# A change to a kernel

A Trainium2 kernel in raw Bass. Each change is traced through the code before it is run; then its result is given, and at the end why.

## The inputs

From the reference program:

~~~python
D_MODEL = 1024
BATCH = 1
SEQ = 256
DEPTH = 1
EPS = 1e-6
CONV_WIDTH = 4
MIX_WIDTH = 2 * D_MODEL
ATT_HEAD_DIM = 64
ATT_WIDTH = MIX_WIDTH // 4
ATT_HEADS = ATT_WIDTH // ATT_HEAD_DIM
Q_BLOCK = 128
SSD_HEAD_DIM = 64
SSD_WIDTH = MIX_WIDTH // 2
SSD_HEADS = SSD_WIDTH // SSD_HEAD_DIM
SSD_GROUPS = 2
SSD_STATE = 128
SSD_CHUNK = 128
SSD_CONV_DIM = SSD_WIDTH + 2 * SSD_GROUPS * SSD_STATE
DT_MIN = 0.001
DT_MAX = 0.1
LRU_WIDTH = MIX_WIDTH // 4
LRU_BLOCKS = 8
LRU_BLOCK_DIM = LRU_WIDTH // LRU_BLOCKS
LRU_C = 8.0
IN_SIZES = (ATT_WIDTH, ATT_WIDTH, ATT_WIDTH, ATT_WIDTH, ATT_HEADS,
            SSD_WIDTH, SSD_CONV_DIM, SSD_HEADS,
            LRU_WIDTH, LRU_WIDTH)
D_IN = sum(IN_SIZES)
DEPTH_2 = 2
MIX_WIDTH_2 = D_MODEL // 2
RET_HEAD_DIM = 128
RET_HEADS = MIX_WIDTH_2 // RET_HEAD_DIM
RET_CHUNK = 128
ROPE_BASE = 10000.0
RWKV_HEAD_DIM = 64
RWKV_HEADS = MIX_WIDTH_2 // RWKV_HEAD_DIM
DECAY_LORA = 64
AAA_LORA = 64
GATE_LORA = 128
CONV_WIDTH_2 = 3
N_GROUPS = 4
def setup_inputs(seed=0):
    out = dict(first_inputs(seed))
    for name, value in second_inputs(seed + 1).items():
        if name != "x":
            out[name + "_2"] = value
    return out
def setup_inputs(seed=0):
    import zlib
    import numpy as np
    out = dict(_drawn_inputs(seed))
    spreads = {}
    factors = {'q_norm_g': 7.177,
     'k_norm_g': 8.0,
     'ssd_conv_b': 2.712,
     'lru_b_a': 8.0,
     'lru_b_x': 8.0,
     'norm1_g_2': 4.027,
     'norm2_g_2': 4.43,
     'final_norm_g_2': 25.321,
     'b_ada_2': 3.425,
     'b_gate_2': 8.0,
     'ret_gn_g_2': 31.384,
     'rwkv_w_lora_2': 2.986,
     'rwkv_k_k_2': 200.0,
     'rwkv_k_a_2': 5.444,
     'rwkv_gn_g_2': 200.0,
     'b_router_group_2': 31.305,
     'b_router_expert_2': 21.041,
     'rwkv_w0_2': 3.062}
    for name, (base, spread) in spreads.items():
        noise = np.random.default_rng([zlib.crc32(name.encode()), seed]).standard_normal(out[name].shape)
        drawn = base * np.exp(spread * noise) if base else spread * noise
        out[name] = jnp.asarray(drawn.astype(out[name].dtype))
    for name, factor in factors.items():
        out[name] = (out[name] * factor).astype(out[name].dtype)
    return out
~~~

## The kernel

This version passes the check below. Parts that the changes do not touch are left out, as marked.

~~~python
import math
from collections import namedtuple
from contextlib import ExitStack
import numpy as np
import concourse.bass as bass
from concourse import mybir
F32 = mybir.dt.float32
I32 = mybir.dt.int32
ALU = mybir.AluOpType
ACT = mybir.ActivationFunctionType
AX = mybir.AxisListType
P = 128
S = 256
NT = S // P
D = 1024
ND = D // P
EPS = 1e-6
LAYERS = 2
A_H, A_D = 8, 64
A_W = A_H * A_D
N_A = A_W // P
X_H, X_D, X_G = 16, 64, 2
# ... lines 23 to 43 left out
N_E, N_G, FF = 32, 4, 512
# ... lines 45 to 49 left out
CHUNK = 64
NC = S // CHUNK
LEVELS = (2, 4, 8, 16, 32)
SLOTS = 3
# ... lines 54 to 60 left out
def constants():
# ... lines 62 to 71 left out
    pair = lambda n: (r64 // (2 * n) == c64 // (2 * n)) & (r64 // n % 2 == 1) & (c64 // n % 2 == 0)
# ... lines 73 to 98 left out
    at, out = 0, {}
# ... lines 100 to 103 left out
def chain(eng, sem, past=0):
# ... lines 105 to 110 left out
class Core:
# ... lines 112 to 114 left out
    def sb(self, name, shape, dt=F32, ctx=None):
        self.tensors += 1
        return (ctx or self.ctx).enter_context(self.nc.sbuf_tensor(f"{name}_{self.tensors}", shape, dt))
    def const(self, name):
        at, n = self.columns[name]
        return self.consts[:, at:at + n]
    def clear(self, sems):
        self.nc.all_engine_barrier()
        numbers = [sem.num for sem in sems]
# ... lines 124 to 126 left out
        for sem in reversed(sems):
# ... lines 128 to 140 left out
ROW_F, ROWS = 32, P
# ... lines 142 to 144 left out
    at = [COL_XBC + X_W, COL_XBC, COL_XBC + 512, COL_ZX, COL_ZX + 512, COL_Q, COL_Q + A_W, COL_XL,
          COL_Q + 2 * A_W, COL_Q + 3 * A_W, COL_ZL]
# ... lines 147 to 156 left out
ADA_STEPS = {t: [("sum", g)] for g, t in enumerate(ADA_AT)}
ADA_STEPS |= {t + 1: [("turn", g)] for g, t in enumerate(ADA_AT)}
LATE_STEPS = [[], [], [("sum", 9)], [("turn", 9)]] + 8 * [[]] + [[("sum", 10)], [("turn", 10)]] + 4 * [[]] + [[("sum", 11)], [("turn", 11)]] + 4 * [[]]
ada_steps = lambda t: ADA_STEPS[t] if t in ADA_STEPS else []
FIRST_SIGNALS = (
    "x_loaded ident_loaded consts_loaded dtf_loaded norm_loaded c_loaded rows_loaded small_loaded later_loaded "
    "cleared rows_cleared dtf_cleared pads_cleared x_squared rstd_ln rstd_done diag_done gain_turned gain_copied u_turned u_left u_right "
    "c_done rows_turned rows_copied tile_done stored ada_step ada_summed ada_stored mods_turned mods_copied "
    "sp_neg sp_exp rate_exp sp_chain scans_done dec_exp dec_done dt_turned dt_copied ncs_done "
    "grow_turned grow_done cb_done cb_copied b_turned b_copied conv silu x_turned x_copied scaled_x "
    "state_done state_copied off_done off_added spread floored exps_done masked y_done y_stored "
    "z_silu gated squared summed ssd_ln ssd_rstd ssd_ready "
# ... lines 169 to 175 stand in the diff
    def __init__(self, k, sem):
        self.k, self.nc, self.sem = k, k.nc, sem
        self.made = self.taken = self.rows = 0
    def slab(self, s, cols):
        n = SLAB // cols
        return self.k.ring[:, s % SLOTS, :].rearrange("p (k c) -> p k c", k=n)
    def wait_slab(self, pe, s):
        pe.wait_ge(self.sem.ring_loaded[s % SLOTS], 16 * (s // SLOTS + 1))
    def fill(self, pe, tiles):
        k, nc, sem = self.k, self.nc, self.sem
# ... lines 186 to 208 left out
        k, nc, sem = self.k, self.nc, self.sem
# ... lines 210 to 224 left out
    def take_sums(self, act, steps):
        k, nc, sem = self.k, self.nc, self.sem
        for kind, g in steps:
            if kind == "turn":
                act.wait_ge(sem.mods_turned, g + 1)
                nc.scalar.activation(k.mods[:, 8 * g:8 * g + 8].rearrange("p (i c) -> p c i", c=2),
                                     k.ps[:, 7, 0:8].rearrange("p (c i) -> p c i", i=4), ACT.Copy).then_inc(sem.mods_copied, 1)
            else:
                act.wait_ge(sem.ada_summed, g + 1)
                nc.scalar.activation(k.ada_rows[:, :], k.ps[:, 7, 0:256], ACT.Copy).then_inc(sem.ada_stored, 1)
    def scale(self, dve, rows):
        k, nc, sem = self.k, self.nc, self.sem
# ... lines 237 to 253 left out
    def store(self, act, tiles):
        k, nc, sem = self.k, self.nc, self.sem
        while self.taken < tiles:
# ... lines 257 to 280 left out
            nc.scalar.activation(out, src, ACT.Copy).then_inc(sem.stored, 1)
            self.taken += 1
def first_loads(k, f, block):
    nc, io, sem = k.nc, k.io, f.sem
    slabs = first_slabs(k)
    @block.sync
    def _(sp):
        def slab(s):
            if SLOTS <= s < RING_SLABS + SLOTS:
                sp.wait_ge(sem.tile_done, FIRST_LAST[s - SLOTS] + 1)
            elif s >= SLOTS:
                sp.wait_ge(sem.out_used, s - SLOTS - RING_SLABS + 1)
            n, c = slabs[s].shape[1:]
            sp.dma_start(k.ring[:, s % SLOTS, :].rearrange("p (k c) -> p k c", k=n), slabs[s]).then_inc(sem.ring_loaded[s % SLOTS], 16)
# ... lines 295 to 303 left out
        for dst, src in f.small_loads:
            sp.dma_start(dst, src).then_inc(sem.small_loaded, 16)
        for dst, src in f.row_loads:
            sp.dma_start(dst, src).then_inc(sem.rows_loaded, 16)
        sp.dma_start(k.pos[:, :], io["positions_2"][0].rearrange("(o s) -> o s", o=1).broadcast_to([P, S])).then_inc(sem.rows_loaded, 16)
        for t in range(N_FIRST):
# ... lines 310 to 312 left out
            if t == 17:
                for dst, src in f.later_loads:
                    sp.dma_start(dst, src).then_inc(sem.later_loaded, 16)
# ... lines 316 to 321 stand in the diff
    row = lambda name: tile_rows(io[name][0])
    taps = lambda name: io[name][0].rearrange("i (r c) -> (i r) c", c=P)
    parts = [("ssd_w", TAPS * N_C, taps("ssd_conv_w")), ("ssd_b", N_C, row("ssd_conv_b")), ("ssd_g", N_X, row("ssd_norm_g")),
# ... lines 325 to 327 left out
    at, cols, loads = ND, {"norm": k.cols[:, 0:ND]}, []
    for name, r, src in parts:
        cols[name] = k.cols[:, at:at + r]
        for c in range(0, P, src.shape[1]):
            loads.append((k.rows[at:at + r, c:c + src.shape[1]], src))
# ... lines 333 to 360 left out
    early = [(k.row_p[0:X_H, 0:1], "ssd_dt_bias"), (k.row_p[ROW_F:ROW_F + A_H, 0:1], "forget_b"),
# ... lines 362 to 370 left out
    f.n_row_loads, f.n_later_loads = len(loads) + 1, len(later)
def first_norm(k, f, block):
    nc, io, sem = k.nc, k.io, f.sem
    gain = k.cols[:, 0:ND]
    @block.scalar
    def _(act):
# ... lines 377 to 391 left out
        nc.scalar.activation(k.x_rstd[:, :], k.x_rstd[:, :], ACT.Ln, bias=k.eps[:, 0:1], scale=1.0 / D).then_inc(sem.rstd_ln, 1)
        act.wait_ge(sem.rstd_ln, 1)
        nc.scalar.activation(k.x_rstd[:, :], k.x_rstd[:, :], ACT.Exp, scale=-0.5).then_inc(sem.rstd_done, 1)
        act.wait_ge(sem.gain_copied, 1)
        for j in range(1, ND, 2):
            act.wait_ge(sem.u_turned, j + 1)
            nc.scalar.activation(k.u_in[:, j, :], k.ps[:, j, 0:S], ACT.Copy, scale=gain[:, j:j + 1]).then_inc(sem.u_right, 1)
    @block.tensor
    def _(pe):
        pe.wait_ge(sem.ident_loaded, 16)
        pe.wait_ge(sem.norm_loaded, 16)
        nc.tensor.transpose(k.ps[:, 7, 0:ND], k.rows[0:ND, :], k.const("ident")[0:ND, 0:ND]).then_inc(sem.gain_turned, 1)
# ... lines 404 to 411 left out
    def _(dve):
        dve.wait_ge(sem.gain_turned, 1)
        nc.vector.tensor_copy(gain, k.ps[:, 7, 0:ND]).then_inc(sem.gain_copied, 1)
        dve.wait_ge(sem.rstd_done, 1)
# ... lines 416 to 422 left out
def rotation_tables(k, f, dve):
    nc, sem = k.nc, f.sem
# ... lines 425 to 429 left out
    step = chain(dve, sem.pos_chain)
# ... lines 431 to 437 left out
        src = angle
# ... lines 439 to 443 left out
    dve.sem_inc(sem.reduced, 1)
def row_of(k, h, n=P):
    return k.const("ident")[0:ROWS, h:h + 1].broadcast_to([ROWS, n])
def ssd_inputs(k, f, block):
    nc, sem, cols = k.nc, f.sem, f.cols
# ... lines 449 to 451 left out
    def _(pe):
# ... lines 453 to 456 left out
        nc.tensor.transpose(k.ps[:, 2, 0:n], k.rows[0:n, :], k.const("ident")[0:n, 0:n]).then_inc(sem.rows_turned, 1)
# ... lines 458 to 461 left out
        for i, src in enumerate((k.sp_rows[0:32, 0:P], k.sp_rows[0:32, P:S], k.dec_rows[0:32, :], k.cs_rows[0:32, 0:P],
                                 k.cs_rows[0:32, P:S])):
# ... lines 464 to 482 left out
        for b in range(2):
# ... lines 484 to 494 left out
            ins.then_inc(sem.x_turned, 1)
    @block.scalar
    def _(act):
        f.store(act, 1)
        act.wait_ge(sem.sp_neg, 1)
        nc.scalar.activation(k.soft[0:ROW_F + A_H, 1, :], k.soft[0:ROW_F + A_H, 1, :], ACT.Exp).then_inc(sem.sp_exp, 1)
        act.wait_ge(sem.small_loaded, 64)
        nc.scalar.activation(k.row_p[0:X_H, 3:4], k.row_p[0:X_H, 3:4], ACT.Exp).then_inc(sem.rate_exp, 1)
# ... lines 503 to 508 left out
        nc.scalar.activation(k.lru_small[:, 1, :], k.lru_small[:, 1, :], ACT.Exp).then_inc(sem.lru_exp, 1)
# ... lines 510 to 515 left out
        act.wait_ge(sem.reduced, 1)
# ... lines 517 to 524 left out
    def _(dve):
# ... lines 526 to 529 left out
        sp = k.sp_rows[rows, :]
# ... lines 531 to 583 left out
        for b in range(2):
            dve.wait_ge(sem.x_turned, b + 1)
# ... lines 586 to 590 left out
def ssd_scan(k, f, block):
    nc, sem, cols = k.nc, f.sem, f.cols
# ... lines 593 to 595 left out
    square, rstd = k.ssd_square, k.ssd_rstd
    @block.tensor
    def _(pe):
# ... lines 599 to 633 left out
        for g in range(X_G):
            f.fill(pe, (24, 26)[g])
            pe.wait_ge(sem.squared, g + 1)
# ... lines 637 to 640 left out
    def _(act):
        f.store(act, 15)
        nc.scalar.preload_act_table_set("natural_log_exp_and_others")
        act.wait_ge(sem.x_turned, 2)
# ... lines 645 to 648 left out
        nc.scalar.activation(k.state[:, :, :], k.ps[:, 2:4, :], ACT.Copy).then_inc(sem.state_copied, 1)
# ... lines 650 to 663 left out
        for g in range(X_G):
            act.wait_ge(sem.gated, g + 1)
            nc.scalar.activation(square[:, g, :, :], z[:, 4 * g:4 * g + 4, :], ACT.Square).then_inc(sem.squared, 1)
            f.store(act, (24, 26)[g])
        nc.scalar.preload_act_table_set("natural_log_exp_and_others")
        for g in range(X_G):
            act.wait_ge(sem.summed, g + 1)
            nc.scalar.activation(rstd[:, g, :], k.ps[:, (4, 6)[g], 0:S], ACT.Ln, bias=k.eps[:, 0:1]).then_inc(sem.ssd_ln, 1)
            act.wait_ge(sem.ssd_ln, g + 1)
            nc.scalar.activation(rstd[:, g, :], rstd[:, g, :], ACT.Exp, scale=-0.5).then_inc(sem.ssd_rstd, 1)
    @block.vector
    def _(dve):
# ... lines 676 to 691 left out
        for r in range(N_X):
# ... lines 693 to 695 left out
            pair = k.cb[:, r // 4 * NT:r // 4 * NT + NT, :].rearrange("p (o c) l -> p o c l", o=1).broadcast_to([P, 2, NT, P])
            nc.vector.tensor_tensor(lm[:, r % 2, :, :, :], lm[:, r % 2, :, :, :], pair, ALU.mult).then_inc(sem.masked, 1)
# ... lines 698 to 715 left out
def attention(k, f, block):
    nc, sem, cols = k.nc, f.sem, f.cols
# ... lines 718 to 782 left out
    def _(act):
        f.store(act, T_XL)
        act.wait_ge(sem.stored, T_XL)
        for n, src in enumerate((kk, q)):
            nc.scalar.activation(k.qk_square[:, n, :], flat(src), ACT.Square).then_inc(sem.qk_squared, 1)
            f.store(act, (30, 32)[n])
        for n in range(2):
            act.wait_ge(sem.qk_summed, n + 1)
            sq = k.qk_square[:, n, :]
            nc.scalar.activation(sq.rearrange("p (b s) -> p b s", b=2), k.ps[:, 2 + 2 * n:4 + 2 * n, :], ACT.Ln,
                                 bias=k.eps[:, 0:1]).then_inc(sem.qk_ln, 1)
            act.wait_ge(sem.qk_ln, n + 1)
            nc.scalar.activation(sq, sq, ACT.Exp, scale=-0.5).then_inc(sem.qk_rstd, 1)
        f.store(act, T_V)
        for j in range(N_A + 2):
# ... lines 798 to 803 left out
            if 1 <= j <= N_A:
# ... lines 805 to 807 left out
                nc.scalar.activation(probs_t[:, (j - 1) % 2, 1, :], k.ps[:, 5, 0:3 * P], ACT.Copy).then_inc(sem.copied_right, 1)
# ... lines 809 to 843 left out
    nc, sem, cols = k.nc, f.sem, f.cols
# ... lines 845 to 857 left out
def modulation_turned(k, f, pe):
    nc, sem = k.nc, f.sem
    pe.wait_ge(sem.later_loaded, 16 * f.n_later_loads)
    pe.wait_ge(sem.sigmoids, 4)
    for g, n in enumerate(f.layer_rows):
        ins = nc.tensor.transpose(k.ps[:, 1, g * P:g * P + n], k.layer_rows[0:n, g, :], k.const("ident")[0:n, 0:n])
    ins.then_inc(sem.layer_rows_turned, 1)
def modulation(k, f, dve):
    nc, sem = k.nc, f.sem
    step = chain(dve, sem.mod_chain)
    dve.wait_ge(sem.layer_rows_turned, 1)
    for g, n in enumerate(f.layer_rows):
        ins = nc.vector.tensor_copy(k.layer_cols[:, g * P:g * P + n], k.ps[:, 1, g * P:g * P + n])
    step(ins)
    dve.wait_ge(sem.mods_copied, N_ADA)
    for l, cols in enumerate(k.cols_2):
# ... lines 874 to 876 left out
        for n, name in enumerate(("norm1", "norm2")):
            scale = mod[:, (3 * n + 1) * ND:(3 * n + 2) * ND]
            ins = nc.vector.scalar_tensor_tensor(scale, scale, 1.0, cols[name], ALU.add, ALU.mult)
    step(ins)
def lru_and_out(k, f, block):
    nc, io, sem, cols = k.nc, k.io, f.sem, f.cols
    r, gate, a, t, xc, z = k.lru_r, k.lru_gate, k.lru_a, k.lru_t, k.lru_xc, k.z_lru
    mix = k.mix
    gate_bank = (0, 0, 1, 1, 2, 2, 0, 0)
# ... lines 886 to 891 stand in the diff
        for n in range(2 * N_L):
            if n == 6:
                pe.wait_ge(sem.sigmoids, 2)
# ... lines 895 to 897 left out
            if n == 5:
                pe.wait_ge(sem.out_copied, N_A)
                for j in range(ND):
                    for half in range(NT):
                        nc.tensor.matmul(k.ps[:, 3 + j // 2, j % 2 * S + half * P:j % 2 * S + (half + 1) * P],
                                         k.x_tok[:, half, j * P:(j + 1) * P], k.const("ident"),
                                         start=j % 2 == 0 and half == 0, stop=False, skip_group_check=True)
        ready = {0: (sem.ssd_ready, 1), 2: (sem.att_ready, 1), 3: (sem.lru_ready, 1)}
        for n, row in enumerate(OUT_ROWS):
# ... lines 907 to 910 left out
            for j in range(ND):
                for m in range(4):
                    ins = nc.tensor.matmul(k.ps[:, 3 + j // 2, j % 2 * S:(j % 2 + 1) * S], slab[:, m, j * P:(j + 1) * P],
                                           mix[:, 4 * row + m, :], start=False, stop=n == 3 and m == 3, skip_group_check=True)
                if n < 3:
# ... lines 916 to 925 stand in the diff
        act.wait_ge(sem.stored, N_FIRST)
        nc.scalar.activation(z[:, :, :], z[:, :, :], ACT.Silu).then_inc(sem.z_lru_silu, 1)
        nc.scalar.activation(k.z_att[:, :, :], k.z_att[:, :, :], ACT.Silu).then_inc(sem.z_att_silu, 1)
        for n in range(2 * N_L):
            act.wait_ge(sem.lru_gates, n // 2 + 1)
            dst, b = ((r, "lru_b_a"), (gate, "lru_b_x"))[n // N_L]
            ins = nc.scalar.activation(dst[:, n % N_L, :], gate_ps(n), ACT.Sigmoid, bias=cols[b][:, n % N_L:n % N_L + 1])
            if n == 1 or n == 3 or n == 7:
                ins.then_inc(sem.sigmoids, 2)
# ... lines 935 to 938 left out
        nc.scalar.activation(a[:, :, :], r[:, :, :], ACT.Exp, scale=-1.0).then_inc(sem.a_done, 1)
        act.wait_ge(sem.square_done, 1)
# ... lines 941 to 949 stand in the diff
        sp, e, w1, w2, rate = (k.lru_small[:, i, :] for i in range(5))
        dve.wait_ge(sem.lru_exp, 2)
# ... lines 952 to 954 left out
        f.scale(dve, 86)
# ... lines 956 to 958 left out
        dve.wait_ge(sem.sigmoids, 4)
# ... lines 960 to 962 left out
        dve.wait_ge(sem.sigmoids, 6)
        step(nc.vector.tensor_tensor(gate[:, :, :], gate[:, :, :], xc[:, :, :], ALU.mult))
        f.scale(dve, 91)
# ... lines 966 to 969 left out
        f.scale(dve, 96)
# ... lines 971 to 973 left out
        for j in range(N_L):
            ins = nc.vector.tensor_tensor_scan(r[:, j, :], a[:, j, :], gate[:, j, :], 0.0, ALU.mult, ALU.add)
# ... lines 976 to 984 stand in the diff
    def at(name, kb, shape, dt=F32):
        end[0] = max(end[0], kb + math.prod(shape) / 256)
# ... lines 987 to 992 stand in the diff
    k.first_const = lambda name: k.first_consts[:, pieces[name][0]:pieces[name][0] + pieces[name][1]]
    k.ada_rows, k.rows, k.cols = at("ada_rows", 57.5, [256]), at("rows", 58.5, [P]), at("cols", 59, [P])
    k.w_dtf, k.dtf = at("w_dtf", 59.5, [ND, ROW_F + A_H]), at("dt_and_f", 60.75, [S])
    k.sp_rows, k.cs_rows, k.dec_rows = at("softplus", 61.75, [S]), at("sums", 62.75, [S]), at("decay_rows", 63.75, [P])
# ... lines 997 to 1001 left out
    k.layer_rows, k.pos = at("layer_rows", 67.75, [LAYERS * 2, P]), at("positions", 117.25, [S], I32)
# ... lines 1003 to 1019 left out
    assert end[0] * 1024 <= RING_AT, end
    k.x_tok = k.x[:, :, :].rearrange("p j s -> p (j s)").rearrange("p (t d) -> p t d", t=NT)
# ... lines 1022 to 1027 stand in the diff
    f = First(k, FirstSignals(*one, ring, ada))
    with nc.Block() as block:
        first_params(k, f, block)
# ... lines 1031 to 1036 left out
    k.clear(one + ring)
# ... lines 1038 to 1055 left out
def mix_slabs_2(k, l):
    w_gate = k.io["w_gate_2"].rearrange("l (k p) c -> l p k c", p=P)
    w_branch = k.io["w_branch_2"].rearrange("l n (k p) c -> l n p k c", p=P)
    w_o = k.io["w_o_2"].rearrange("l (k p) c -> l p k c", p=P)
    slabs = in_slabs(k, l)
    for n in BRANCHES:
        slabs += [w_gate[l, :, :, n * D + i * 512:n * D + (i + 1) * 512] for i in range(2)]
        slabs += [w_branch[l, n]]
    return slabs + [w_o[l, :, :, i * 512:(i + 1) * 512] for i in range(2)]
# ... lines 1065 to 1085 left out
def turn(nc, k, out, src, half, by="ident_64"):
    return nc.tensor.matmul(out, src, k.const(by)[half, :], start=True, stop=True)
class Layer:
    def __init__(self, k, l, sems):
        self.k, self.l, self.nc = k, l, k.nc
        self.sem = sems
        self.past = Past(*(n * l for n in SIGNALS.values()))
# ... lines 1093 to 1096 left out
    def wait_slab(self, pe, i):
        n = self.l * N_MIX + i
        pe.wait_ge(self.k.mix_loaded[n % SLOTS], 16 * (n // SLOTS + 1))
# ... lines 1100 to 1159 left out
        at, place = 2 * P * l, {}
        for name, r, src in parts:
# ... lines 1162 to 1170 left out
def layer_loads(k, y, block):
    l, sem, past, io = y.l, y.sem, y.past, k.io
    slabs = mix_slabs_2(k, l)
    @block.sync
    def _(sp):
        def load(i):
            n = l * N_MIX + i
            kk, c = slabs[i].shape[1:]
            dst = k.ring[:, n % SLOTS, 0:kk * c].rearrange("p (k c) -> p k c", k=kk)
            sp.dma_start(dst, slabs[i]).then_inc(k.mix_loaded[n % SLOTS], 16)
# ... lines 1181 to 1192 left out
            slot = group_slot(k, g)[:, part * GROUP // 2:(part + 1) * GROUP // 2]
            arrived = sem.down_right if g % 3 == 2 and part else sem.group_loaded[(g + 1) % 2]
            sp.dma_start(slot, expert_rows(io, l, g // 3, g % 3, part)).then_inc(arrived[l], 16)
# ... lines 1196 to 1205 stand in the diff
        for i in range(SLOTS, N_MIX - 2):
            left(i - SLOTS)
            load(i)
# ... lines 1209 to 1214 left out
        for i in range(N_MIX - 2, N_MIX):
            left(i - SLOTS)
            load(i)
        for i in range(SLOTS):
            left(N_MIX - SLOTS + i)
            load_gate(1 + (N_MIX * (l + 1) + i) % SLOTS)
# ... lines 1221 to 1225 left out
                load_half(g, part)
def norm_in(k, y, block):
    nc, sem, past = k.nc, y.sem, y.past
# ... lines 1229 to 1263 stand in the diff
        mod = k.mod[:, l, 3 * ND:5 * ND]
        dve.tensor_tensor(k.spread_mod[:, l, :, :], mod_8, by_row(mod, ND), ALU.mult)
        ins = dve.tensor_tensor(k.w_shift[:, l, :, :], k.w_router[:, l, :, :], by_row(mod[:, 0:ND], N_G + N_E), ALU.mult)
    ins.then_inc(sem.shift_ready, 1)
    dve.wait_ge(sem.shift_ready, 1)
# ... lines 1269 to 1289 stand in the diff
    dve.tensor_copy(k.row_mod[:, :, :, :].rearrange("p l n j -> p (l n j)"), k.ps[:, 7, 128:128 + LAYERS * 2 * ND]
                    )
def keep_busy(k, pe, bank, n):
    for _ in range(n):
        pe.matmul(k.ps[:, bank, 0:S], k.const("mean_d"), k.consts[:, 0:S], start=True, stop=True)
def squares(k, y, act):
    sem, past = y.sem, y.past
    for i in range(ND // 2):
        js = slice(2 * i, 2 * i + 2)
        if y.l:
            act.wait_ge(sem.x_updated, past.x_updated - ND + 2 * i + 2)
        act.activation(k.h[:, js, :], k.x[:, js, :], ACT.Square).then_inc(sem.squared, 1)
def mean_of_squares(k, y, pe):
    sem, past = y.sem, y.past
    for j in range(ND):
        if j % 2 == 0:
            pe.wait_ge(sem.squared, past.squared + j // 2 + 1)
        ins = pe.matmul(k.ps[:, 2, 0:S], k.const("mean_d"), k.h[:, j, :], start=j == 0, stop=j == ND - 1)
    ins.then_inc(sem.mean_done, 1)
def rwkv_inputs(k, y, block):
    nc, sem, past, cols = k.nc, y.sem, y.past, k.cols_2[y.l]
# ... lines 1311 to 1357 left out
    def _(act):
# ... lines 1359 to 1379 left out
        nc.scalar.activation(e[:, :, :], kh[:, :, :], ACT.Square).then_inc(sem.kk_sq, 1)
        keep(6)
        act.wait_ge(sem.g_done, past.g_done + 1)
        nc.scalar.activation(k.rwkv_gate[:, :, :], two(4), ACT.Copy).then_inc(sem.g_stored, 1)
        keep(7)
        act.wait_ge(sem.kk_clamped, past.kk_clamped + 1)
        nc.scalar.activation(e[:, :, :], e[:, :, :], ACT.Ln).then_inc(sem.kk_ln, 1)
        act.wait_ge(sem.kk_ln, past.kk_ln + 1)
        nc.scalar.activation(e[:, :, :], e[:, :, :], ACT.Exp, scale=-0.5).then_inc(sem.kk_rstd, 1)
# ... lines 1389 to 1391 left out
        nc.scalar.activation(e[:, :, :], dm[:, :, :], ACT.Exp, scale=-LW_SCALE).then_inc(sem.exps, 1)
        keep(10)
        act.wait_ge(sem.used, past.used + 2)
        nc.scalar.activation(e[:, :, :], dm[:, :, :], ACT.Exp, scale=LW_SCALE).then_inc(sem.exps, 1)
# ... lines 1396 to 1398 left out
        nc.scalar.activation(e[:, :, :], dm[:, :, :], ACT.Exp, scale=LW_SCALE).then_inc(sem.exps, 1)
        nc.scalar.activation(k.chunk_ends[:, :, :], k.chunk_ends[:, :, :], ACT.Exp, scale=LW_SCALE).then_inc(sem.ends_ready, 1)
# ... lines 1401 to 1419 left out
        at = chunks(cs[:, :, :])
# ... lines 1421 to 1465 left out
def rwkv_chunks(k, y, block):
    nc, sem, past = k.nc, y.sem, y.past
# ... lines 1468 to 1593 left out
    def _(act):
# ... lines 1595 to 1599 left out
        nc.scalar.activation(kb_tok[:, :, 2, :, :].rearrange("p n j d -> p n (j d)"), k.ps[:, 6:8, 0:N_M * CHUNK],
                             ACT.Copy).then_inc(sem.kb_stored, 1)
        for n in range(len(LEVELS)):
            for g in range(2):
                act.wait_ge(sem.z_done, past.z_done + 2 * n + g + 1)
                nc.scalar.activation(z[:, 2 * g:2 * g + 2, :, :].rearrange("p c j s -> p c (j s)"),
                                     k.ps[:, 2:4, 0:N_M * CHUNK], ACT.Copy).then_inc(sem.z_stored, 1)
# ... lines 1607 to 1632 left out
    def _(dve):
# ... lines 1634 to 1636 left out
        def mask(c):
            dve.wait_ge(sem.gram_done, past.gram_done + c + 1)
            for b, (name, out) in enumerate((("bet_masks", sem.inv_t_in), ("kap_masks", sem.gram_masked))):
# ... lines 1640 to 1665 left out
        for c in range(NC):
# ... lines 1667 to 1669 left out
            if c < NC - 1:
                dve.wait_ge(sem.s_done, past.s_done + c + 1)
                scale = k.chunk_ends[:, c, :].rearrange("p (b i o) -> p b i o", b=2, o=1).broadcast_to([P, 2, 2, CHUNK])
# ... lines 1673 to 1675 left out
def rwkv_norm(k, y, block):
    nc, sem, past, cols = k.nc, y.sem, y.past, k.cols_2[y.l]
# ... lines 1678 to 1680 left out
    rstd = k.gram[:, 1, :, :, :, :].rearrange("p a b c d -> p (a b c d)")
# ... lines 1682 to 1692 left out
    def _(act):
        act.wait_ge(sem.y_stored, past.y_stored + NC)
        nc.scalar.activation(sq, y2, ACT.Square).then_inc(sem.rw_squared, 1)
        y.store(act, "mean")
        act.wait_ge(sem.rw_var, past.rw_var + 1)
        nc.scalar.activation(banks(rstd), k.ps[:, 4:6, :], ACT.Ln, bias=k.eps[:, 2:3]).then_inc(sem.rw_ln, 1)
        act.wait_ge(sem.rw_ln, past.rw_ln + 1)
        nc.scalar.activation(rstd, rstd, ACT.Exp, scale=-0.5).then_inc(sem.rw_rstd, 1)
# ... lines 1701 to 1713 left out
def retention(k, y, block):
    nc, sem, past, cols = k.nc, y.sem, y.past, k.cols_2[y.l]
    rot, tmp, sc, p = k.rot, k.rot_tmp, k.ret_scores, k.p_ret
    rows, sq, rstd = tmp[:, 0:4, :], tmp[:, 4:8, :], rot[:, 0:4, :]
# ... lines 1718 to 1748 left out
    def _(act):
# ... lines 1750 to 1752 left out
        nc.scalar.activation(banks(sq), k.ps[:, 2:4, :], ACT.Square).then_inc(sem.ret_squared, 1)
        y.store(act, "ret_out")
        act.wait_ge(sem.ret_var, past.ret_var + 1)
        nc.scalar.activation(banks(rstd), k.ps[:, 6:8, :], ACT.Ln, bias=k.eps[:, 1:2]).then_inc(sem.ret_ln, 1)
        act.wait_ge(sem.ret_ln, past.ret_ln + 1)
        nc.scalar.activation(rstd, rstd, ACT.Exp, scale=-0.5).then_inc(sem.ret_rstd, 1)
# ... lines 1759 to 1780 left out
        at = k.columns["decay_0"][0]
# ... lines 1782 to 1809 left out
def merge(k, y, block):
    nc, sem, past, cols = k.nc, y.sem, y.past, k.cols_2[y.l]
# ... lines 1812 to 1815 left out
    def _(pe):
# ... lines 1817 to 1843 left out
        def route(j):
# ... lines 1845 to 1848 left out
            if j % 4 == 3:
                ins.then_inc(sem.x_turned, 1)
# ... lines 1851 to 1870 left out
    def _(act):
        for n in range(3):
            for j in range(ND):
# ... lines 1874 to 1879 left out
                nc.scalar.activation(gates[:, j, :], k.ps[:, t % 4, 0:S], ACT.Sigmoid,
                                     bias=cols["b_gate"][:, b:b + 1]).then_inc(sem.gate_stored, 1)
        nc.scalar.preload_act_table_set("natural_log_exp_and_others")
        for b in range(2):
            act.wait_ge(sem.x_turned, past.x_turned + b + 1)
# ... lines 1885 to 1887 left out
        ins.then_inc(sem.token_sums, 1)
        act.wait_ge(sem.token_sum, past.token_sum + 1)
        nc.scalar.activation(k.token_rstd[:, :], k.token_rstd[:, :], ACT.Ln, bias=k.eps[:, 0:1], scale=1.0 / D
                             ).then_inc(sem.ln_done, 1)
        act.wait_ge(sem.ln_done, past.ln_done + 2)
        nc.scalar.activation(k.token_rstd[:, :], k.token_rstd[:, :], ACT.Exp, scale=-0.5).then_inc(sem.rstd_done, 1)
    @block.vector
    def _(dve):
# ... lines 1896 to 1913 left out
        dve.wait_ge(sem.token_sums, past.token_sums + 1)
        nc.vector.tensor_tensor(k.token_rstd[:, :], k.square_sums[:, 0, :], k.square_sums[:, 1, :], ALU.add
                                ).then_inc(sem.token_sum, 1)
# ... lines 1917 to 1919 left out
def rest_loads(k, y, sp):
    io, l, rest = k.io, y.l, y.sem.rest[y.l]
    wide = k.rest_wide
    with overflow(k, y, sp):
        sp.wait_ge(rest.sums, 1)
        sp.dma_start(io["expert_weights"], k.rest_t[0:N_E, :]).then_inc(rest.saved, 16)
        sp.wait_ge(rest.saved, 16)
        src = io["expert_weights"].rearrange("(o e) s -> o (e s)", o=1).broadcast_to([P, N_E * S])
        sp.dma_start(wide[:, :, :].rearrange("p e s -> p (e s)"), src).then_inc(rest.saved, 16)
        with sp.Fori(0, N_E) as e:
            sp.wait_ge(rest.products, e * 2 + 2)
            sp.dma_start(k.ring[:, 0, :], io["w_exp_gate_2"][l, :, e, :]).then_inc(rest.gate_loaded, 16)
            sp.dma_start(k.ring[:, 1, :], io["w_exp_up_2"][l, :, e, :]).then_inc(rest.up_loaded, 16)
# ... lines 1933 to 1935 left out
        sp.wait_ge(rest.products, 2 * N_E + 2)
def rest_products(k, y, pe):
    nc, sem, past, rest = k.nc, y.sem, y.past, y.sem.rest[y.l]
    h2, gu = k.h2, k.rest_gu
    loaded = (rest.gate_loaded, rest.up_loaded, rest.down_loaded)
    with overflow(k, y, pe):
# ... lines 1942 to 1946 left out
        pe.wait_ge(rest.sums, 1)
# ... lines 1948 to 1952 left out
        with pe.Fori(0, N_E) as e:
            pe.wait_ge(rest.sums, e * 2 + 2)
# ... lines 1955 to 1962 left out
            pe.wait_ge(rest.sums, e * 2 + 4)
# ... lines 1964 to 1971 left out
def rest_activations(k, y, act):
    nc, rest = k.nc, y.sem.rest[y.l]
    with overflow(k, y, act):
        with act.Fori(0, N_E) as e:
            act.wait_ge(rest.products, e * 2 + 3)
            act.wait_ge(rest.sums, e * 2 + 2)
            nc.scalar.activation(k.rest_gate[:, :, :, :].rearrange("p b f s -> p (b f s)"), k.ps[:, 0:2, :], ACT.Silu
                                 ).then_inc(rest.activations, 1)
def rest_sums(k, y, dve):
# ... lines 1981 to 1984 left out
    with overflow(k, y, dve):
        dve.wait_ge(rest.products, 1)
        nc.vector.tensor_copy(k.rest_t[:, :], k.ps[:, 0, 0:S]).then_inc(rest.sums, 1)
# ... lines 1988 to 1991 left out
        ins.then_inc(rest.sums, 1)
        dve.wait_ge(rest.saved, 32)
        with dve.Fori(0, N_E) as e:
            dve.wait_ge(rest.activations, e + 1)
            nc.vector.tensor_tensor(flat(gate[:, :, :, :]), flat(gate[:, :, :, :]), k.ps[:, 2:4, :], ALU.mult
                                    ).then_inc(rest.sums, 1)
            dve.wait_ge(rest.sums, e * 2 + 3)
# ... lines 1999 to 2002 left out
            ins.then_inc(rest.sums, 1)
        dve.wait_ge(rest.products, 2 * N_E + 2)
def add_experts(k, y, block):
    nc, sem, past = k.nc, y.sem, y.past
# ... lines 2007 to 2013 left out
def router(k, y, block):
    nc, sem, past = k.nc, y.sem, y.past
# ... lines 2016 to 2024 left out
    def _(pe):
        keep_busy(k, pe, 1, 15)
        pe.wait_ge(sem.mask_ready, past.mask_ready + 1)
        both = mask[:, :, :].rearrange("p t e -> p (t e)")
# ... lines 2029 to 2034 left out
        ins.then_inc(sem.ranks_done, 1)
        keep_busy(k, pe, 1, 2)
    @block.scalar
    def _(act):
        act.wait_ge(sem.rstd_done, past.rstd_done + 2)
        for b in range(2):
            for t in range(NT):
                c = slice(b * 512 // ND, (b + 1) * 512 // ND)
                ins = nc.scalar.activation(h2_tok[:, t, :, c],
                                           k.ps[:, 4 + 2 * t + b, :].rearrange("p (c j) -> p j c", j=ND), ACT.Copy,
                                           scale=k.token_rstd[:, t:t + 1])
        ins.then_inc(sem.tokens_copied, 1)
    @block.vector
    def _(dve):
# ... lines 2049 to 2058 left out
        dve.wait_ge(sem.rstd_done, past.rstd_done + 2)
# ... lines 2060 to 2066 left out
        nc.vector.tensor_tensor(grp_exp[:, :, :], groups, wide(top[0][:, :, :], N_G), ALU.subtract).then_inc(sem.grp_in, 1)
# ... lines 2068 to 2076 left out
        nc.vector.tensor_tensor(mask[:, :, :], chosen[0][:, :, :], chosen[1][:, :, :], ALU.add).then_inc(sem.mask_ready, 1)
        nc.vector.tensor_tensor(top[2][:, :, :], top[1][:, :, :], top[0][:, :, :], ALU.subtract).then_inc(sem.exp_in, 1)
        dve.wait_ge(sem.ranks_done, past.ranks_done + 1)
# ... lines 2080 to 2089 left out
        ins = dve.tensor_tensor(k.pick[:, t, es, :], slot, number, ALU.is_equal)
    ins.then_inc(y.sem.picked, 1)
def router_rest(k, y, dve):
    nc, sem, past = k.nc, y.sem, y.past
# ... lines 2094 to 2112 left out
    nc.vector.tensor_tensor(k.rest[:, :, 0:N_E], hit[:, :, :], weight[:, :, :], ALU.mult).then_inc(sem.weights_ready, 1)
def experts(k, y, block):
    nc, sem, past, l = k.nc, y.sem, y.past, y.l
# ... lines 2116 to 2121 left out
    def _(pe):
        def gather(q):
            pe.wait_ge(sem.picked, past.picked + q + 1)
            for b, left in enumerate((sem.rows_left, sem.rows_right)):
# ... lines 2126 to 2149 left out
        def scatter_rows(q):
            for j in range(ND):
                if j % 4 == 0:
                    pe.wait_ge(sem.y_rows_stored, past.y_rows_stored + 2 * q + j // 4 + 1)
                ins = nc.tensor.matmul(k.ps[:, 4 + j // 2, j % 2 * S:(j % 2 + 1) * S], y_rows[:, j, :],
                                       scatter[:, q % 2, :], start=q == 0 and j % 2 == 0, stop=q == N_QUAD - 1,
                                       skip_group_check=True)
# ... lines 2157 to 2160 left out
        pe.wait_ge(sem.tokens_copied, past.tokens_copied + 1)
# ... lines 2162 to 2194 left out
    def _(act):
        def take_rows(q):
            act.wait_ge(sem.gathered, past.gathered + 2 * q + 2)
            for j in range(4, ND):
                ins = nc.scalar.activation(rows[:, q % 2, j, :], k.ps[:, 3, j % 4 * P:(j % 4 + 1) * P], ACT.Identity,
                                           bias=shift[:, j:j + 1], scale=gain[:, j:j + 1])
# ... lines 2201 to 2203 left out
        nc.scalar.activation(k.grp_exp[:, :, :], k.grp_exp[:, :, :], ACT.Exp).then_inc(sem.grp_out, 1)
        act.wait_ge(sem.exp_in, past.exp_in + 1)
        nc.scalar.activation(k.top[2][:, :, :], k.top[2][:, :, :], ACT.Exp).then_inc(sem.exp_out, 1)
        out = y_rows[:, :, :].rearrange("p j c -> p (j c)")
        for q in range(N_QUAD):
# ... lines 2209 to 2221 left out
            nc.scalar.activation(out[:, 0:512], k.ps[:, 1, :], ACT.Copy).then_inc(sem.y_rows_stored, 1)
            act.wait_ge(sem.groups_used, past.groups_used + 3 * q + 3)
            nc.scalar.activation(out[:, 512:D], k.ps[:, 0, :], ACT.Copy).then_inc(sem.y_rows_stored, 1)
# ... lines 2225 to 2260 left out
def memory_map(k):
    base = (k.nc.sbuf_base + 31) // 32 * 32
    def at(name, kb, shape, dt=F32):
        return k.nc.alloc_sbuf_tensor_at(name, [P, *shape], dt, offset=base + int(kb * 1024))
# ... lines 2265 to 2294 left out
    k.logits = at("logits", small, [NT, N_G + N_E])
    k.rest = at("rest", small + 0.5, [NT, P])
    for n, name in enumerate(("hit", "mask", "rank", "weight")):
        k.router_small.append(at(name, small + 1.5 + n / 4, [NT, N_E]))
    k.hit, k.mask, k.rank, k.weight = k.router_small
    k.chosen = [at(f"chosen{i}", small + 2.5 + i / 4, [NT, N_E]) for i in range(2)]
    k.top = [at(f"top{i}", small + 3 + i / 32, [NT, 1]) for i in range(3)]
    k.index, k.prob = at("index", small + 3 + 3 / 32, [NT, 1]), at("prob", small + 3 + 4 / 32, [NT, 1])
    k.group, k.grp_exp = at("group", small + 3 + 5 / 32, [NT, N_G]), at("grp_exp", small + 3 + 6 / 32, [NT, N_G])
# ... lines 2304 to 2310 stand in the diff
SIGNALS = dict(
    squared=4, mean_done=1, ln_done=2, rstd_done=2, scaled=8, h_ready=8, lora_loaded=48, tile_done=40, shifted=14,
    stored=26, kept=14, squashed=2, wa_done=1, g_done=1, kk_sq=1, w_sig=1, a_sig=1, kk_sum=1, kk_done=1,
# ... lines 2314 to 2318 left out
    rotated=1, scores_done=1, decayed=1, out_done=1, ret_centred=1,
    ret_squared=1, ret_var=1, ret_ln=1, ret_rstd=1, ret_chain=7, ret_scaled=1, ret_ready=1, zeros=2, conv_ready=1,
    gate_done=24, gate_stored=24, product_done=24, product_used=24, merge_chain=16, w_o_done=8, x_added=8,
# ... lines 2322 to 2328 stand in the diff
Rest = namedtuple("Rest", "saved gate_loaded up_loaded down_loaded products activations sums")
def kept(k):
    k.sin, k.cos = k.sb("sin", [P, S]), k.sb("cos", [P, S])
    k.mod = k.sb("mod", [P, LAYERS, 6 * ND])
    k.keep = k.sb("one_less_mu", [P, LAYERS, N_K])
    k.layer_cols = k.sb("layer_cols", [P, LAYERS * 2 * P])
    k.wa_lora, k.g_lora = k.sb("wa_lora", [P, MW]), k.sb("g_lora", [P, MW])
    k.w_router = k.sb("w_router", [P, LAYERS, ND, N_G + N_E])
    k.b_router = k.sb("b_router", [P, LAYERS, N_G + N_E])
    k.row_mod = k.sb("row_mod", [P, LAYERS, 2, ND])
    k.rest_t = k.sb("rest_t", [P, S])
    k.overflow = k.sb("overflow", [1, 1], I32)
    k.router_small = []
# ... lines 2342 to 2349 stand in the diff
                    for l in range(LAYERS)])
    with nc.Block() as block:
        for l in range(LAYERS):
            y = Layer(k, l, sems)
# ... lines 2354 to 2363 left out
        finish(k, Layer(k, LAYERS, sems), block)
def finish(k, y, block):
    nc, io, sem, past = k.nc, k.io, y.sem, y.past
# ... lines 2367 to 2369 left out
    def _(act):
        squares(k, y, act)
        act.wait_ge(sem.mean_done, past.mean_done + 1)
        nc.scalar.activation(k.rstd[:, :], k.ps[:, 2, 0:S], ACT.Ln, bias=k.eps[:, 0:1]).then_inc(sem.ln_done, 1)
        act.wait_ge(sem.ln_done, past.ln_done + 1)
        nc.scalar.activation(k.rstd[:, :], k.rstd[:, :], ACT.Exp, scale=-0.5).then_inc(sem.rstd_done, 1)
        for b in range(2):
            act.wait_ge(sem.final_turned, b + 1)
            nc.scalar.activation(k.y_tok[:, 1, cols(b)], k.ps[:, 6 + b, :], ACT.Copy).then_inc(sem.final_right, 1)
# ... lines 2379 to 2390 left out
    def _(dve):
        dve.wait_ge(sem.rstd_done, past.rstd_done + 1)
# ... lines 2393 to 2399 left out
    def _(sp):
        for b in range(2):
            for t, copied in enumerate((sem.final_left, sem.final_right)):
# ... lines 2403 to 2410 left out
        k.eps = k.sb("eps", [P, 3])
        k.ones = k.sb("ones", [P, S])
        k.x = k.sb("x", [P, ND, S])
        k.mods = k.sb("mods", [P, LAYERS * 6 * ND])
        k.rstd = k.sb("rstd", [P, S])
        k.ps = ctx.enter_context(nc.psum_tensor("ps", [P, 8, 512], F32))
        kept(k)
        k.ring = nc.alloc_sbuf_tensor_at("ring", [P, SLOTS, SLAB], F32, offset=(nc.sbuf_base + 31) // 32 * 32 + RING_AT)
# ... lines 2419 to 2447 left out
~~~

## The check

Each version is built for the chip and then run in the instruction-level simulator with its race detector on. The run must end, and the outputs must be finite and agree with the reference within bounds. A version can fail by a data race, a semaphore race, a deadlock, NaN or inf, wrong values, a read of memory that it has not written, or a refusal by the build. The simulator fills memory that was never written with NaN and refuses most reads of bytes that still belong to an earlier tile. The race detector takes semaphore waits and drains, with what follows from them, as order. Queue order serves between TensorE's matmuls and transposes, except in the row-tile case below; on another engine it does not order a compute instruction's write after an earlier compute instruction's read, whatever the distance. It also counts as data races, when nothing orders them, two engines on one PSUM bank and 32-partition quadrant, reads included; two matmuls from different row tiles of one tiling mode into one bank and quadrant; and two Pool instructions in which different Q7 cores both read or both write the same 16 partitions, the cores being counted from each operand's start partition. A wait on an engine's compute instruction covers its earlier compute instructions. Most reads of SBUF or PSUM bytes last written under another tensor's name are refused, padding included.

## Change 1, to the kernel above

~~~diff
--- before.py
+++ after.py
@@ -169,7 +169,7 @@
     "qk_squared qk_summed qk_ln qk_rstd qk_ready logits_done peak_done probs_done peak_chain scaled turned "
     "copied_left copied_right out_done out_copied z_att_silu att_ready "
     "lru_conv lru_exp lru_gates sigmoids rate_done tanh_done a_done square_done root_done lru_chain z_lru_silu lru_ready lru_pads "
-    "out_used x_summed pos_chain reduced sines layer_rows_turned mod_chain"
+    "out_used x_summed pos_chain reduced sines layer_rows_turned mod_chain shift_ready shift_done"
 ).split()
 FirstSignals = namedtuple("FirstSignals", FIRST_SIGNALS + ["ring_loaded", "ada_loaded"])
 class First:
@@ -316,6 +316,13 @@
         slab(RING_SLABS)
         for r in range(1, len(OUT_ROWS)):
             slab(RING_SLABS + r)
+        for i, src in enumerate(mix_slabs_2(k, 0)[:SLOTS]):
+            if i < SLOTS - 1:
+                sp.wait_ge(sem.out_used, i + 2)
+            else:
+                sp.wait_ge(sem.x_summed, 4)
+            n, c = src.shape[1:]
+            sp.dma_start(k.ring[:, i, 0:n * c].rearrange("p (k c) -> p k c", k=n), src).then_inc(k.mix_loaded[i], 16)
 def first_params(k, f, block):
     nc, io, sem = k.nc, k.io, f.sem
     tile_rows = lambda ap: ap.rearrange("(r c) -> r c", c=P)
@@ -886,6 +893,12 @@
     gate_ps = lambda n: k.ps[:, gate_bank[n], n % 2 * S:n % 2 * S + S]
     @block.tensor
     def _(pe):
+        def mean_of_tiles(b):
+            pe.wait_ge(k.early["squared"], b + 1)
+            for j in (2 * b, 2 * b + 1):
+                ins = nc.tensor.matmul(k.ps[:, 2, 0:S], k.const("mean_d"), k.x_square[:, j, :], start=j == 0, stop=j == ND - 1)
+            if j == ND - 1:
+                ins.then_inc(k.early["mean_done"], 1)
         pe.wait_ge(sem.lru_conv, TAPS * N_L)
         pe.wait_ge(sem.later_loaded, 16 * f.n_later_loads)
         pe.wait_ge(sem.stored, N_FIRST)
@@ -916,10 +929,16 @@
                     f.modulate(pe, LATE_STEPS[n * ND + j])
                 if n == 3 and j % 2:
                     ins.then_inc(sem.x_summed, 1)
+                    if j > 1:
+                        mean_of_tiles(j // 2 - 1)
             if n < 3:
                 ins.then_inc(sem.out_used, 1)
             if n == 2:
                 modulation_turned(k, f, pe)
+                pe.wait_ge(sem.sigmoids, 6)
+        shift_products(k, f, pe)
+        mean_of_tiles(ND // 2 - 1)
+        gain_rows(k, f, pe)
     @block.scalar
     def _(act):
         f.store(act, N_FIRST)
@@ -941,9 +960,17 @@
         nc.scalar.activation(t[:, :, :], t[:, :, :], ACT.Sqrt).then_inc(sem.root_done, 1)
         for step in LATE_STEPS[ND:]:
             f.take_sums(act, step)
-        for b in (1, 3):
+        nc.scalar.preload_act_table_set("natural_log_exp_and_others")
+        pair = lambda a, b: a[:, 2 * b:2 * b + 2, :].rearrange("p j s -> p (j s)")
+        for b in range(ND // 2):
             act.wait_ge(sem.x_summed, b + 1)
-            nc.scalar.activation(k.x[:, 2 * b:2 * b + 2, :].rearrange("p j s -> p (j s)"), k.ps[:, 3 + b, :], ACT.Copy)
+            nc.scalar.activation(pair(k.x_square, b), k.ps[:, 3 + b, :], ACT.Square).then_inc(k.early["squared"], 1)
+            if b == 1:
+                nc.scalar.activation(pair(k.x, b), k.ps[:, 3 + b, :], ACT.Copy)
+        act.wait_ge(k.early["mean_done"], 1)
+        nc.scalar.activation(k.rstd[:, :], k.ps[:, 2, 0:S], ACT.Ln, bias=k.eps[:, 0:1]).then_inc(k.early["ln_done"], 1)
+        act.wait_ge(k.early["ln_done"], 1)
+        nc.scalar.activation(k.rstd[:, :], k.rstd[:, :], ACT.Exp, scale=-0.5).then_inc(k.early["rstd_done"], 1)
     @block.vector
     def _(dve):
         step = chain(dve, sem.lru_chain)
@@ -976,9 +1003,12 @@
         step(ins)
         nc.vector.tensor_tensor(mix[:, N_A + N_X:, :], r[:, :, :], z[:, :, :], ALU.mult).then_inc(sem.lru_ready, 1)
         modulation(k, f, dve)
-        for b in (0, 2):
-            dve.wait_ge(sem.x_summed, b + 1)
+        dve.wait_ge(sem.later_loaded, 16 * f.n_later_loads)
+        router_weights(k, f, dve)
+        for b in (0, 2, 3):
+            dve.wait_ge(k.early["squared"], b + 1)
             nc.vector.tensor_copy(k.x[:, 2 * b:2 * b + 2, :].rearrange("p j s -> p (j s)"), k.ps[:, 3 + b, :])
+        router_constants(k, f, dve)
 def first_memory(k):
     base = (k.nc.sbuf_base + 31) // 32 * 32
     end = [0]
@@ -987,6 +1017,8 @@
         return k.nc.alloc_sbuf_tensor_at(name, [P, *shape], dt, offset=base + int(kb * 1024))
     k.u_in, k.mix = at("u", 0, [ND, S]), at("mix", 8, [MIX // P, S])
     k.ada_ring, k.ada_sum = at("ada_ring", 24, [ADA_SLOTS, ADA_ROWS, ADA_COLS]), at("ada_sum", 48, [2, ADA_COLS])
+    k.x_square = at("first_squares", 0, [ND, S])
+    k.w_shift, k.spread_mod = at("w_shift", 36, [LAYERS, ND, N_G + N_E]), at("spread_mod", 40, [LAYERS, 2 * ND, ND])
     k.x_junk = at("x_squares", 8, [NT, D])
     pieces, n = layout(first_constants())
     k.first_consts = at("first_constants", 56, [n])
@@ -1022,6 +1054,8 @@
 def first_block(k):
     nc = k.nc
     first_memory(k)
+    k.early = {n: nc.alloc_semaphore(name=f"layers_{n}") for n in ("squared", "mean_done", "ln_done", "rstd_done")}
+    k.mix_loaded = [nc.alloc_semaphore(name=f"mix_slot{i}_loaded") for i in range(SLOTS)]
     one = [nc.alloc_semaphore(name=n) for n in FIRST_SIGNALS]
     ring = [nc.alloc_semaphore(name=f"ring{i}_loaded") for i in range(SLOTS)]
     ada = [nc.alloc_semaphore(name=f"ada{i}_loaded") for i in range(ADA_SLOTS)]
@@ -1196,10 +1230,10 @@
         def load_gate(i):
             sp.dma_start(group_slot(k, 0)[:, i * SLAB:(i + 1) * SLAB], io["w_exp_gate_2"][l, :, i, :]
                          ).then_inc(sem.group_loaded[1][l], 16)
-        for i in range(SLOTS):
-            if l:
+        if l:
+            for i in range(SLOTS):
                 sp.wait_ge(sem.groups_used, past.groups_used - 1)
-            load(i)
+                load(i)
         for dst, src in ((k.wa_lora[0:64, :], io["rwkv_w_lora_2"][l]), (k.wa_lora[64:P, :], io["rwkv_a_lora_2"][l]),
                          (k.g_lora[:, :], io["rwkv_g_lora_2"][l])):
             sp.dma_start(dst, src).then_inc(sem.lora_loaded, 16)
@@ -1229,35 +1263,28 @@
     mod = k.mod[:, y.l, :]
     @block.scalar
     def _(act):
-        if y.l == 0:
-            nc.scalar.preload_act_table_set("natural_log_exp_and_others")
-        squares(k, y, act)
-        act.wait_ge(sem.mean_done, past.mean_done + 1)
-        nc.scalar.activation(k.rstd[:, :], k.ps[:, 2, 0:S], ACT.Ln, bias=k.eps[:, 0:1]).then_inc(sem.ln_done, 1)
-        act.wait_ge(sem.ln_done, past.ln_done + 1)
-        nc.scalar.activation(k.rstd[:, :], k.rstd[:, :], ACT.Exp, scale=-0.5).then_inc(sem.rstd_done, 1)
+        if y.l:
+            squares(k, y, act)
+            act.wait_ge(sem.mean_done, past.mean_done + 1)
+            nc.scalar.activation(k.rstd[:, :], k.ps[:, 2, 0:S], ACT.Ln, bias=k.eps[:, 0:1]).then_inc(sem.ln_done, 1)
+            act.wait_ge(sem.ln_done, past.ln_done + 1)
+            nc.scalar.activation(k.rstd[:, :], k.rstd[:, :], ACT.Exp, scale=-0.5).then_inc(sem.rstd_done, 1)
         for j in range(ND):
             act.wait_ge(sem.scaled, past.scaled + j + 1)
             nc.scalar.activation(k.h[:, j, :], k.h[:, j, :], ACT.Identity, bias=mod[:, j:j + 1]).then_inc(sem.h_ready, 1)
     @block.tensor
     def _(pe):
-        mean_of_squares(k, y, pe)
-        if y.l == 0:
-            router_products(k, y, pe)
-        else:
-            keep_busy(k, pe, 1, 9)
+        if y.l:
+            mean_of_squares(k, y, pe)
+            keep_busy(k, pe, 1, 5)
     @block.vector
     def _(dve):
-        if y.l == 0:
-            router_weights(k, y, dve)
         dve.wait_ge(sem.rstd_done, past.rstd_done + 1)
         for j in range(ND):
             nc.vector.scalar_tensor_tensor(k.h[:, j, :], k.x[:, j, :], mod[:, ND + j:ND + j + 1], k.rstd[:, :],
                                            ALU.mult, ALU.mult).then_inc(sem.scaled, 1)
-        if y.l == 0:
-            router_constants(k, y, dve)
-def router_weights(k, y, dve):
-    sem = y.sem
+def router_weights(k, f, dve):
+    sem = f.sem
     by_row = lambda a, n: a.rearrange("p (j o) -> p j o", o=1).broadcast_to([P, a.shape[1], n])
     mod_8 = k.const("mod_8").rearrange("p (o c) -> p o c", o=1).broadcast_to([P, 2 * ND, ND])
     for l in range(LAYERS):
@@ -1269,21 +1296,21 @@
     for l in range(LAYERS):
         gain = k.mod[:, l, 4 * ND:5 * ND]
         dve.tensor_tensor(k.w_router[:, l, :, :], k.w_router[:, l, :, :], by_row(gain, N_G + N_E), ALU.mult)
-def router_products(k, y, pe):
-    sem = y.sem
-    pe.wait_ge(sem.shift_ready, 1)
+def shift_products(k, f, pe):
+    pe.wait_ge(f.sem.shift_ready, 1)
     sums = k.ps[:, 7, 0:LAYERS * (N_G + N_E)]
+    for j in range(ND):
+        pe.matmul(sums, k.ones[:, 0:P], k.w_shift[:, :, j, :], start=j == 0, stop=j == ND - 1, skip_group_check=True)
+def gain_rows(k, f, pe):
     rows = k.ps[:, 7, 128:128 + LAYERS * 2 * ND]
     spread = k.spread_mod[:, :, :, :].rearrange("p l (n j) c -> p (l n) j c", n=2)
-    for j in range(ND):
-        pe.matmul(sums, k.ones[:, 0:P], k.w_shift[:, :, j, :], start=j == 0, stop=j == ND - 1, skip_group_check=True)
     at = k.columns["by_8"][0] + P - P // ND
     for j in range(ND):
         ins = pe.matmul(rows, k.consts[:, at - P // ND * j:at - P // ND * j + P], spread[:, :, j, :], start=False,
                         stop=j == ND - 1, skip_group_check=True)
-    ins.then_inc(sem.shift_done, 1)
-def router_constants(k, y, dve):
-    sem = y.sem
+    ins.then_inc(f.sem.shift_done, 1)
+def router_constants(k, f, dve):
+    sem = f.sem
     dve.wait_ge(sem.shift_done, 1)
     dve.tensor_tensor(k.b_router[:, :, :], k.b_router[:, :, :],
                       k.ps[:, 7, 0:LAYERS * (N_G + N_E)].rearrange("p (l c) -> p l c", l=LAYERS), ALU.add)
@@ -2304,7 +2331,6 @@
     k.slots = at("expert_slots", 44.25, [2, GROUP])
     k.squares = at("squares", 36, [2, NT, 512])
     k.square_sums, k.token_rstd = at("square_sums", 44, [2, NT]), at("token_rstd", 44 + 1 / 32, [NT])
-    k.w_shift, k.spread_mod = at("w_shift", 36, [LAYERS, ND, N_G + N_E]), at("spread_mod", 40, [LAYERS, 2 * ND, ND])
     k.rest_wide = at("expert_weights_wide", 59.5, [N_E, S])
     k.rest_gate, k.rest_gu = at("gate_act", 93, [2, 2, S]), at("gate_up", 97, [2, 2, S])
     assert base + RING_AT + 4 * SLOTS * SLAB <= k.nc.sbuf_usable_end, (base, k.nc.sbuf_usable_end)
@@ -2322,7 +2348,7 @@
     logits_done=1, grp_in=1, grp_out=1, exp_in=1, exp_out=1, scatter_ready=8, router_chain=21,
     gathered=16, groups_used=24, act_done=8, gu_done=8, gu_turned=8, gu_t_ready=8, down_done=8, y_rows_stored=16,
     scattered=7, sums_done=4, x_updated=8, final_turned=0, final_left=0, final_right=0, final_stored=0,
-    shift_ready=0, shift_done=0, x_turned=2, token_sums=1, token_sum=1, tokens_copied=1, mask_ready=1, ranks_done=1,
+    x_turned=2, token_sums=1, token_sum=1, tokens_copied=1, mask_ready=1, ranks_done=1,
     picked=8, weights_ready=1, scatter_turned=8, rows_left=8, rows_right=8, weight_chain=10, weighted=8)
 Signals = namedtuple("Signals", [*SIGNALS, "group_loaded", "down_right", "rest"])
 Past = namedtuple("Past", SIGNALS)
@@ -2342,8 +2368,7 @@
 def second_block(k):
     nc, io = k.nc, k.io
     memory_map(k)
-    k.mix_loaded = [nc.alloc_semaphore(name=f"mix_slot{i}_loaded") for i in range(SLOTS)]
-    sems = Signals(*(nc.alloc_semaphore(name=n) for n in SIGNALS),
+    sems = Signals(*(k.early[n] if n in k.early else nc.alloc_semaphore(name=n) for n in SIGNALS),
                    [[nc.alloc_semaphore(name=f"expert_slot{i}_loaded_layer{l}") for l in range(LAYERS)] for i in range(2)],
                    [nc.alloc_semaphore(name=f"down_right_loaded_layer{l}") for l in range(LAYERS)],
                    [Rest(*(nc.alloc_semaphore(name=f"rest_{n}_layer{l}") for n in Rest._fields))
~~~

### Trace

1. Hunks in order.
- FIRST_SIGNALS gains `shift_ready`, `shift_done`.
- `first_loads`: SP loads three mix slabs of layer 0 into ring slots 0, 1, 2, on `mix_loaded`.
- `lru_and_out` PE: `mean_of_tiles` (bank 2), a wait for sigmoids 6, `shift_products` and `gain_rows` (bank 7).
- ACT: table preload, four Squares out of banks 3..6 into `x_square`, a copy for b=1, Ln and Exp into `k.rstd`.
- DVE: `router_weights`, copies for b=0, 2, 3, `router_constants`.
- `first_memory`: `x_square` at 0 KiB, `w_shift` at 36, `spread_mod` at 40.
- `first_block`: four early semaphores and `mix_loaded`, allocated before `one`.
- `layer_loads` and `norm_in`: layer 0 loses its initial loads, squares, mean and rstd; `keep_busy` goes from 9 to 5.
- Router helpers take `f`; the `shift_*` names leave SIGNALS; `second_block` reuses the early semaphores.

2. Ring slots. The `at` list has 11 entries, so 11 input slabs, numbers 0..10, then output rows 0..3 as slabs 11..14. Slots are 11%3=2, 12%3=0, 13%3=1, 14%3=2. New load i=0 writes slot 0 after `out_used` 2, which is row 1 (slab 12) finished. i=1 writes slot 1 after `out_used` 3, row 2 (slab 13). i=2 writes slot 2 after `x_summed` 4, incremented on the last matmul of row 3 (slab 14). Each wait names the exact last reader. The DMAs before them in those slots had landed, since PE waited for the slabs before it read them.

3. Their consumers. Layer 0 `wait_slab` for i=0..2 waits for `16 * (0 + 1)` = 16 on `mix_loaded[i]`, and each got one +16. Load i=3 comes after `left(0)`, so no two DMAs are in flight on one of these semaphores. `k.clear(one + ring)` does not list `mix_loaded` or `k.early`, so neither the counts nor a transfer in flight is cleared. The ring keeps its name and base, and the slice `0:n * c` equals the one of `load`.

4. Does PE overwrite bank 2 under a reader? `gate_bank` puts gates 4 and 5 in bank 2; ACT reads them in Sigmoid n=4, 5. The increments of 2 fall at n=1, 3, 7, so 6 is reached at n=7. PE waits for 6 after row n=2 and first touches bank 2 in row 3. Attention's use of banks 2..5 precedes `att_ready`, waited for before row 2. Covered.

5. `mean_of_tiles` by hand. Row 3, j=1: `x_summed` becomes 1, no call. j=3: `x_summed` 2, then b=0 waits for squared 1, which needs only `x_summed` 1. j=5: b=1 needs `x_summed` 2. j=7: `x_summed` 4, b=2 needs 3. After `shift_products`, b=3 needs squared 4, available from `x_summed` 4. start falls at tile 0, stop and the increment at tile 7. Its `ins` and `j` are local, so the outer loop is undisturbed. Clearing bank 2 bits leaves banks 3..6 accumulating.

6. Do ACT and DVE meet in banks 3..6? ACT squares bank 3+b after `x_summed` b+1. DVE copies banks 3, 5, 6 after squared 1, 3, 4, so ACT has left each. Bank 4 is read by ACT alone, twice. PE has finished bank 3+b by then and writes only higher ones, 2 or 7. The k.x writes come after the identity matmuls on `x_tok`, which PE issued at n==5 ahead of row 3, and a wait on `x_summed` covers them.

7. `x_square`, 8 KiB from 0, over `u_in`. ACT waited for `stored` N_FIRST, behind every projection matmul that read u. mix starts at 8 KiB and is not hit. Tensors between lines 997 and 1019 are left out. If an LRU buffer sat there, its readers come before `lru_ready`, which PE awaits before row 3, so before `x_summed` 1. All eight tiles are written under the new name before PE reads them.

8. `w_shift`: 2·8·36·4 = 2304 bytes, 36 to 38.25 KiB. `spread_mod`: 2·16·8·4 = 1024 bytes, 40 to 41. Both lie over `ada_ring`, 24 to 48. Is the ring quiet? `modulation` waits for `mods_copied` N_ADA, reached through sums of every product DVE made from the ring, so even DVE's own old reads are ordered through another engine, and every load has been consumed. `router_weights` comes after that.

9. DVE chain. The `k.mod` writes end in `step(ins)`; the body of `chain` is left out, but its step must wait where passing code reads results straight after. `shift_ready` is on the last `w_shift` product, waited for before `w_router` is scaled in place. `w_router` and `b_router` arrive in loads whose lines are left out; the added wait takes all of `later_loads`.

10. Bank 7. The late steps put turn 11 at index 19, i.e. row 2, j=3. PE waits for `shift_ready`, behind `mods_copied` N_ADA, before `shift_products`. Its start at j=0 clears the bank's bits; `gain_rows` uses columns 128..159 without start, so its first write overwrites and the rest add, as the Trainium skill's PSUM page gives it. The bank 2 mean in between does not touch those bits. DVE reads after `shift_done`.

11. Could this cycle? PE's wait for `shift_ready` needs DVE past `modulation`, which needs `layer_rows_turned` (PE, end of row 2) and `mods_copied` (ACT, before its Squares). Neither needs PE's later work. Sigmoids 6 needs the gates up to gate 7, issued before the rows. DVE's final wait for `shift_done` needs squared 4 from ACT, which never waits for DVE there. In its new loads SP waits only for PE. No cycle.

12. Constants on PE: `mean_d`, `by_8` and `k.ones` are read in the first block. Where PE or DVE waits for `consts_loaded`, and who fills ones, is left out. PE does follow DVE through `lru_ready` and `shift_ready`, so any wait on DVE's side carries over.

13. Semaphore totals. Layer 0 sees squared 4, `mean_done` 1, `ln_done` 1, `rstd_done` 1 from the first block, as `norm_in` produced. `merge` waits for `ln_done` 2 and adds the second; layer 1's past values 4, 1, 2, 2 still hold. DVE in `norm_in` waits for `rstd_done` 1, already there. k.rstd and k.x cross `k.clear`'s all-engine barrier, as do `row_mod` and `b_router`. The early semaphores stand before `one` in allocation, so the cleared run is not broken by them.

14. Removed waits of layer 0: PE on squared and `shift_ready`, ACT on `mean_done` and `ln_done`, DVE on `shift_ready` and `shift_done`. Each has its counterpart in the first block. Square, Copy, Ln and Exp are legal on ACT from PSUM, and the copies on DVE read one PSUM input.

15. Weighing: no fault was met. The riskiest new access is PE's mean into bank 2, closed by `pe.wait_ge(sem.sigmoids, 6)`; next is the ring refill, closed by the slot arithmetic 11%3=2. What remains is the unprinted load waits for the constants. The forecast is a pass.

Verdict before the run: it passes the check (chance of passing: 84 in 100).

### Result

The version passed the check. It also gave the right result on a Trainium2 chip.

## Why change 1 passed

A near version failed with a data race:

~~~text
PsumBankConflict: PSUM bank conflict (core 0): Activation READ(ps) and the earlier DVE READ(ps) both use PSUM bank 3, partitions 0-31, and nothing orders them: the earlier instruction is DVE instruction #360 and engine Activation is only synchronized with DVE instructions through #341.
Prior Instruction I-2442 : DVE TensorCopy wait:S[x_summed]>=1 out=[dt.float32@x_4_set:[[2048, 128], [1, 512]]] in=[dt.float32@ps_set+1536:[[4096, 128], [1, 512]]] 
[cut]
~~~

From that version to this one:

~~~diff
--- before.py
+++ after.py
@@ -1007,5 +1007,5 @@
         router_weights(k, f, dve)
         for b in (0, 2, 3):
-            dve.wait_ge(sem.x_summed, b + 1)
+            dve.wait_ge(k.early["squared"], b + 1)
             nc.vector.tensor_copy(k.x[:, 2 * b:2 * b + 2, :].rearrange("p j s -> p (j s)"), k.ps[:, 3 + b, :])
         router_constants(k, f, dve)
~~~

The new ACT loop reads all four sum banks: `nc.scalar.activation(pair(k.x_square, b), k.ps[:, 3 + b, :], ACT.Square)`. DVE now copies three of them, banks 3, 5 and 6. `x_summed` orders each reader only after PE, so it cannot keep the two readers apart. The line that does is `dve.wait_ge(k.early["squared"], b + 1)`: it counts ACT's Squares, so DVE opens bank 3+b only once ACT's Square of it is complete. Bank 4 needs nothing, since ACT alone squares and copies it.

The near version had `dve.wait_ge(sem.x_summed, b + 1)` there. Its message shows this pair: a DVE TensorCopy with `wait:S[x_summed]>=1`, input `ps_set+1536` (3·512, bank 3), against an Activation read of bank 3, partitions 0-31, with "nothing orders them". The activation is likely the Square of b=0. Banks 5 and 6 lacked the order too; the message names only bank 3. The kernel before the change was safe because ACT copied banks 4 and 6 and DVE banks 3 and 5.

The rule that reads count comes from the message, the check's text and the Trainium skill's PSUM page, which measured ScalarE-read with VectorE-read raising `PSUM_COLLISION`. The near version on a chip: not run.

The trace in hindsight. The forecast was right. Step 6 decided it: DVE takes banks 3, 5 and 6 after squared 1, 3 and 4, and bank 4 stays with ACT. Step 15 ranked the mean into bank 2 as riskiest, while the near version broke at the reads of step 6, which the trace had closed with the right wait. Steps 7, 9 and 12 rested on left-out lines: the buffers of `first_memory`, the body of `chain`, the load waits of the constants. Step 8 took `ada_ring`'s end from `ada_sum` at 48, and step 11's "SP waits only for PE" passes over left-out lines of the load loop. The pass in simulator and on chip leaves no sign of a fault in these for this version.

To carry over. When a change makes a second engine read PSUM banks that another engine already reads, check for each shared bank that one reader waits on the other's completion; a common wait on the TensorE producer does not order the two.
